# A change to a kernel

A Trainium2 kernel in raw Bass. Each change is traced through the code before it is run; then its result is given, and at the end why.

## The inputs

From the reference program:

~~~python
D_MODEL = 1024
BATCH = 1
SEQ = 512
DEPTH = 1
GRID_W = 64
CTX_LEN = 256
D_FF = 2816
MACARON_WEIGHT = 0.5
S5_WIDTH = 512
S5_GROUP = 16
S5_GROUPS = S5_WIDTH // S5_GROUP
S5_STATE = 64
GLA_HEADS = 4
GLA_DK = 64
GLA_DV = 128
GLA_KEY = GLA_HEADS * GLA_DK
GLA_VAL = GLA_HEADS * GLA_DV
GLA_GATE_RANK = 16
GLA_GATE_NORM = 16.0
GLA_CHUNK = 64
N_DIR = 2
N_BRANCH = 2
N_MOD = 9
RMS_EPS = 1e-6
D_IN = S5_WIDTH + 2 * GLA_KEY + 2 * GLA_VAL + N_DIR * GLA_GATE_RANK + N_BRANCH * D_MODEL
kernel_name = 'hybrid_s5_gla_macaron_dit_layer'
f32 = jnp.float32
~~~

The reference program's inputs, by name, type and shape:

~~~text
x: float32 [1, 512, 1024]
c: float32 [1, 1024]
ctx: float32 [1, 256, 1024]
c_ctx: float32 [1024]
ada_w: float32 [1, 1024, 9216]
ada_b: float32 [1, 9216]
ffn1_norm: float32 [1, 1024]
ffn1_w_gate: float32 [1, 1024, 2816]
ffn1_w_up: float32 [1, 1024, 2816]
ffn1_w_down: float32 [1, 2816, 1024]
mix_norm: float32 [1, 1024]
w_in: float32 [1, 1024, 4128]
s5_lambda_re: float32 [1, 2, 32, 64]
s5_lambda_im: float32 [1, 2, 32, 64]
s5_log_dt: float32 [1, 2, 32]
s5_b_re: float32 [1, 2, 32, 64, 16]
s5_b_im: float32 [1, 2, 32, 64, 16]
s5_c_re: float32 [1, 2, 32, 16, 64]
s5_c_im: float32 [1, 2, 32, 16, 64]
s5_d: float32 [1, 512]
s5_glu_w: float32 [1, 512, 512]
s5_glu_b: float32 [1, 512]
s5_out: float32 [1, 512, 1024]
gla_gate_up: float32 [1, 2, 16, 256]
gla_gate_b: float32 [1, 2, 256]
gla_norm: float32 [1, 512]
gla_out: float32 [1, 512, 1024]
w_o: float32 [1, 1024, 1024]
ffn2_norm: float32 [1, 1024]
ffn2_w_gate: float32 [1, 1024, 2816]
ffn2_w_up: float32 [1, 1024, 2816]
ffn2_w_down: float32 [1, 2816, 1024]
final_norm: float32 [1024]
~~~

## The kernel

This version passes the check below. Parts that the changes do not touch are left out, as marked.

~~~python
from contextlib import ExitStack
import math
import numpy as np
import concourse.bass as bass
from concourse import mybir
F32 = mybir.dt.float32
F32R = mybir.dt.float32r
I32 = mybir.dt.int32
ALU = mybir.AluOpType
ACT = mybir.ActivationFunctionType
AX = mybir.AxisListType
P = 128
D = 1024
KD = D // P
FF = 2816
NL, NC = 512, 256
NT = NL + NC
# ... lines 18 to 23 left out
NCH = NT // CH
# ... lines 25 to 28 left out
RANK = 16
LC = 64
GRID_W = 64
# ... lines 32 to 34 left out
SEG = 4
# ... lines 36 to 41 left out
    def __init__(self, jobs, tiles, side, late=False):
# ... lines 43 to 45 left out
    def gu(self, v):
        return self.jobs + v * self.step
    def side(self, v):
        return self.jobs + v * self.step + 1
# ... lines 50 to 55 left out
        self.reps, self.tiles, self.side, self.segs, self.units, self.jobs = reps, tiles, side, segs, units, jobs
        self.late = late
# ... lines 58 to 60 left out
        self.jseg = Seg(0, tiles, side, late).count
def _parts(spec):
    parts, segs, units, jobs = [], 0, 0, 0
    for reps, tiles, side, late in spec:
        p = Part(reps, tiles, side, late, segs, units, jobs)
        parts.append(p)
        segs, units, jobs = segs + reps, units + reps * p.useg, jobs + reps * p.jseg
# ... lines 68 to 76 left out
LAST_BANKS = (4, 6, 2, 0)
# ... lines 78 to 107 left out
def is_folded(g):
    return ADA_START < g < ADA_MIX
# ... lines 110 to 113 left out
def ada_summed(nth):
    return ADA_START if nth == 0 else None if nth == 1 else ADA_START + nth - 1
UNIT, JOB = {}, {}
# ... lines 117 to 141 left out
NADA = 9 * KD
# ... lines 143 to 233 left out
def build(nc, a, out):
# ... lines 235 to 238 left out
    u_scr = nc.dram_tensor("u_scr", [CH, GC, G, NCH], F32).ap()
# ... lines 240 to 242 left out
    def place(name, shape, dt, at=None):
        size = int(np.prod(shape[1:])) * 4
        off = top[0] if at is None else at
        t = nc.alloc_sbuf_tensor_at(name, shape, dt, offset=off)
        if at is None:
            top[0] += (size + 63) // 64 * 64
        assert off + size <= nc.sbuf_usable_end, (name, off + size)
        return t
    KB = 1024
    w_raw = place("w_raw", [P, SLOTS, 1024], F32)
    w_hi_at = top[0]
    w_hi = place("w_hi", [P, SLOTS, 1024], F32R)
# ... lines 255 to 262 stand in the diff
    ones = place("ones", [P, P], F32)
    vt = place("vt", [P, P], F32)
    mod = place("mod", [P, NADA, 2], F32)
# ... lines 266 to 275 left out
    dg5 = place("dg5", [P, G // 4], F32)
    strip_eye = place("strip_eye", [P, GC], F32)
    root = place("root", [P, NT // P], F32)
# ... lines 279 to 290 stand in the diff
    ada_at = (nc.sbuf_usable_end - 4 * (ADA_RING + 2) * D) // 64 * 64
    ada_w = place("ada_w", [P, ADA_RING, D], F32, at=ada_at)
    ada_acc = place("ada_acc", [P, 2, D], F32, at=ada_at + 4 * ADA_RING * D)
# ... lines 294 to 420 left out
    ps = nc.alloc_psum_tensor("ps", [P, 8, 512], F32)
    def lat(j):
        return ps[:, 2 * (j % 4), :]
    def ctx_(j):
        return ps[:, 2 * (j % 4) + 1, :]
# ... lines 426 to 438 left out
    def two(t, b):
        return t[:, 2 * b:2 * b + 2, :]
    def lam_p(c):
        return ps[:, 2 * c + 1, :].rearrange("p (k g) -> p k g", g=DG)
    def scan_part(c, shape):
        return ps[:, 5 + 2 * c, 0:int(np.prod(shape))].rearrange("p (k g) -> p k g", g=DG)
    def turned(c):
        return (lat, ctx_)[c % 2](MJ["yt", c // 2])
    def by_banks(part, f):
# ... lines 448 to 463 stand in the diff
        return ctx_(j)[:, 0:2 * KD].rearrange("p (t v) -> p t v", v=2)
    ADA_COL = 384
    HALF = [slice(0, NL // 2), slice(NL // 2, NL)]
    def rows_half(h):
        return ctx_(JOB["ffn2"] + 3 * h)[:, NL // 2:NL // 2 + 2]
    def ssq_half(c):
        return ctx_(JOB["ffn2"] + 3)[:, c]
# ... lines 471 to 486 left out
    with ExitStack() as es:
        def sem(name):
            return es.enter_context(nc.semaphore(name))
        job_done = sem("job_done")
# ... lines 491 to 510 left out
        ms_ok = sem("ms_ok")
        root_ok = sem("root_ok")
        root_inv = sem("root_inv")
        shift_ok = sem("shift_ok")
# ... lines 515 to 520 stand in the diff
        act_half_ok = sem("act_half_ok")
        sq_ok = sem("sq_ok")
        ssq_ok = sem("ssq_ok")
        rstd_ok = sem("rstd_ok")
# ... lines 525 to 549 left out
        dve_own = sem("dve_own")
# ... lines 551 to 643 left out
        def _(sp):
            def unit(n, src, view):
                s = n % 4 if isinstance(n, int) else None
                sp.wait_ge(w_split, n + 1)
                sp.dma_start(view, src).then_inc(w_here[s], 16)
# ... lines 649 to 666 left out
            def s5_batch(i):
                sp.wait_ge(s5_in_used, i + 1)
                gs = bass.ds(i * 8, 8)
                for d in range(NDIR):
                    for q, name in enumerate(("s5_b_re", "s5_b_im")):
                        src = a[name][0, d, gs].rearrange("g p c -> p g c")
                        sp.dma_start(bm[64 * q:64 * q + 64, d, :, :], src).then_inc(s5_in, 16)
                        sp.dma_start(bms[64 - 64 * q:128 - 64 * q, d, :, :], src).then_inc(s5_in, 16)
# ... lines 675 to 840 left out
        def _(pool):
# ... lines 842 to 849 left out
            def parts(s, cols, made):
# ... lines 851 to 853 left out
                pool.tensor_tensor(w_lo[:, s, 0:cols], w_raw[:, s, 0:cols], w_hi[:, s, 0:cols].bitcast(F32),
                                   ALU.subtract).then_inc(w_split, 1)
# ... lines 856 to 859 left out
            def split_low_rank(n):
# ... lines 861 to 863 left out
                src = w_raw[:, s, 0:c].rearrange("p (k c) -> p k c", k=KD)
                hi = w_hi[:, s, 0:c].rearrange("p (k c) -> p k c", k=KD)
                side = w_lo[:, s, 0:2 * c].rearrange("p (k h c) -> p h k c", k=KD, h=2)
                pool.tensor_scalar(hi, src, 1.0, 1.0, ALU.mult, ALU.mult).then_inc(hi_made, 1)
                pool.tensor_scalar(side[:, 1, :, :], src, 1.0, 1.0, ALU.mult, ALU.mult)
                pool.wait_ge(hi_made, n + 1)
                pool.tensor_tensor(side[:, 0, :, :], src, hi.bitcast(F32), ALU.subtract).then_inc(w_split, 1)
            def ffn(units, jobs, parts_, fresh):
                def seg(part, i):
                    js = Seg(jobs + part.jobs, part.tiles, part.side)
                    for v in range(part.useg):
# ... lines 875 to 880 left out
                        else:
# ... lines 882 to 884 left out
                            pool.wait_ge(job_done, i * part.jseg + (user + 1))
# ... lines 886 to 912 left out
            for b, (kind, n, i) in enumerate(BLOCKS):
# ... lines 914 to 916 left out
                if kind == "down":
                    src, hi, lo = raw_down(n, i), down_half(w_hi, b), down_half(w_lo, b)
                else:
                    src, hi, lo = block_source(n, i), half_of(w_hi, b), half_of(w_lo, b)
                pool.tensor_tensor(lo, src, hi.bitcast(F32), ALU.subtract).then_inc(block_lo, 1)
# ... lines 922 to 925 left out
        def _(pe):
            def split_mm(terms, between=None):
                last = None
                first = True
                for n, term in enumerate(terms):
                    if len(term) == 2:
                        pe.wait_ge(*term)
                        continue
                    sh, sl, moving = term
                    for q, (st, part) in enumerate(((sl, 0), (sh, 1), (sh, 0))):
                        for mv in moving:
                            last = pe.matmul(mv[2], st, mv[part], start=(first and q == 0),
                                             stop=(n == len(terms) - 1 and q == 2))
                        if between:
                            between(n, q)
                    first = False
                return last
# ... lines 943 to 1001 left out
            row_products(0, 0, KD - 1)
            turn_lambda()
            row_products(0, KD - 1)
# ... lines 1005 to 1011 stand in the diff
                    if v == 0:
                        pe.wait_ge(s5_in, i * (16 * 14) + 16 * 14)
                        for d in range(NDIR):
                            for q in range(2):
                                c = (2 * d + q) * P
                                transpose(ctx_(j)[:, c:c + P],
                                          c_in[:, d, q:q + 2, :].rearrange("p r s -> p (r s)"))
                    for g in range(4):
                        last = transpose(lat(j)[:, P * g:P * g + P], bp[:, g, :, :].rearrange("p s c -> p (s c)"))
                else:
                    lag0 = h % 2
                    for g in range(4):
# ... lines 1024 to 1029 stand in the diff
                    for v in range(ada_vecs(g)):
                        last = pe.matmul(cols[:, t, v:v + 1], ada_vec(g, v)[:, P * t:P * t + P], ones[:, 0:1],
                                         start=True, stop=True)
                return last
            def ada_sum(cols, g, n):
                t, v = n // 2, n % 2
                pe.matmul(cols[:, t, v:v + 1], ada_vec(g, v)[:, P * t:P * t + P], ones[:, 0:1], start=True, stop=True)
            def folded_sums(cols, g):
                pe.wait_ge(folded, folds_made(g))
                n = FOLD_BLOCKS
                for t in range(fold_width(g) // FOLDS // P):
                    last = pe.matmul(cols[:, n * t:n * t + n], ada_vec(g, 0)[:, P * t:P * t + P], fold_ones[:, :],
                                     start=True, stop=True)
                return last
# ... lines 1044 to 1085 left out
            def first_jobs(units, jobs):
                def part_hi(v, k, c):
                    wh, wl = wv((units + v) % 4, KD, P)
                    for r, st in enumerate((wl, wh)):
                        pe.matmul(lat(jobs + v)[:, c], st[:, k, :], h_hi[:, k, c], start=(k == 0 and r == 0), stop=False)
                def part_lo(v, k, c):
                    wh = wv((units + v) % 4, KD, P)[0]
# ... lines 1093 to 1117 left out
            def ffn(units, jobs, parts, n, norms, act_base):
                two = n == NT
                def seg(part, i):
                    tiles = part.tiles
                    u0 = units + part.units
                    un = i * part.useg + u0
# ... lines 1124 to 1143 stand in the diff
                        pe.wait_ge(w_split, un + (v + 5))
                        slot_free(js.gu(v))
                        joint_hi(v, 0)
                        for k in range(JOINT_FROM):
# ... lines 1148 to 1155 left out
                    for v in range(joint, 2 * tiles):
# ... lines 1157 to 1160 left out
                        s, j = (u0 + v) % 4, js.gu(v)
                        pe.wait_ge(w_split, un + (v + 5))
                        slot_free(j)
                        nth = part.segs + i
                        g = ada_summed(nth)
                        wh, wl = wv(s, KD, P)
                        terms = []
# ... lines 1168 to 1179 stand in the diff
                                if n == 0:
                                    slot_free(js.down(2))
# ... lines 1182 to 1199 stand in the diff
                        if k == 0:
                            if q == 0:
                                pe.wait_ge(w_split, un + (2 * tiles + v + 5))
# ... lines 1203 to 1211 stand in the diff
                    def lat_step(e, k):
                        v, q = e // part.per_down, e % part.per_down
                        j = js.down(e)
                        if k == 0:
                            if q == 0:
                                pe.wait_ge(w_split, un + (2 * tiles + v + 5))
                            slot_free(j)
                        wh, wl = wv((u0 + 2 * tiles + v) % 4, tiles, P * part.per_down)
# ... lines 1220 to 1225 left out
                    def ctx_step(e):
                        j = js.down_ctx(e)
                        slot_free(j)
                        wh, wl = wv((u0 + 2 * tiles + e // part.per_down) % 4, tiles, P * part.per_down)
# ... lines 1230 to 1236 left out
                    def act_here(k):
                        pe.wait_ge(act_lo_ok, i * SEG + (act_base + part.segs * SEG + k + 1))
                    ahead = 2 if part.side else 3
                    for k in range(tiles - 1):
                        act_here(k)
                        for e in range(ahead):
                            if two and part.segs + i == 0 and e == 2 and k == 0:
                                pe.wait_ge(gu_ok, tiles)
# ... lines 1245 to 1267 left out
            def tall_terms(name, q, j, toks, c=P):
                n = UNIT[name] + q
                wh, wl = wv(n % 4, KD, c)
                terms = []
                for k in range(KD):
                    mv = [(h_hi[:, k, 0:NL], h_lo[:, k, 0:NL], lat(j)[0:c, :])]
# ... lines 1274 to 1277 left out
            def tall_job(name, q, j, toks, c=P):
                pe.wait_ge(w_split, UNIT[name] + q + 5)
                wait_read(pe, j)
                split_mm(tall_terms(name, q, j, toks, c)).then_inc(job_done, 1)
            def input_part(p):
# ... lines 1283 to 1287 left out
                wh, wl = wv(n % 4, KD, P)
                split_mm([(wh[:, k, :], wl[:, k, :], [(h_hi[:, k, c], h_lo[:, k, c], lat(j)[:, 0:c.stop - c.start])])
                          for k in range(KD)]).then_inc(job_done, 1)
            def latents(name, q, j, c, k0, k1):
                wh, wl = wv((UNIT[name] + q) % 4, KD, c)
# ... lines 1293 to 1297 left out
            def contexts(name, q, j, c, k0, k1):
                wh, wl = wv((UNIT[name] + q) % 4, KD, c)
# ... lines 1300 to 1308 left out
            def low_rank_hi(k, o, c):
                side = wv(UNIT["glr"] % 4, KD, 4 * RANK)[1]
                pe.matmul(o, side[:, k, :], h_hi[:, k, c], start=(k == 0), stop=(k == KD - 1), skip_group_check=True)
            def low_rank_lo(k, o, c):
                wh = wv(UNIT["glr"] % 4, KD, 2 * RANK)[0]
# ... lines 1314 to 1617 left out
            def bank_free(kind, h, e=0):
# ... lines 1619 to 1622 left out
                bank = LAST_BANKS[i]
# ... lines 1624 to 1627 left out
            def last_down(h, e):
# ... lines 1629 to 1632 left out
                wh, wl = down_half(w_hi, b), down_half(w_lo, b)
# ... lines 1634 to 1678 left out
        def _(act):
            own = [0]
            def link(ins):
                own[0] += 1
                ins.then_inc(act_own, 1)
                act.wait_ge(act_own, own[0])
# ... lines 1685 to 1687 left out
            for name, n in rows:
                src = a[name]
                while len(src.shape) > 1:
                    src = src.rearrange("a b -> (a b)") if len(src.shape) == 2 else src.rearrange("a b c -> (a b c)")
                act.dma_start(vecs[r0:r0 + n, :], src.rearrange("(r p) -> r p", p=P)).then_inc(vec_in, 16)
# ... lines 1693 to 1707 left out
            act.activation(vt[:, :], lat(j)[:, 0:P], ACT.Copy).then_inc(slot_read[j % 4], 1)
            was_read(act, j)
            act.wait_ge(consts, 10)
            for v, row in enumerate((104, 112)):
                act.activation(cs[:, :, v], vt[:, row:row + 8], ACT.Silu)
                ins = act.activation(cs_wide[:, :, v], vt[:, row:row + 8], ACT.Silu)
            ins.then_inc(silu_c, 1)
# ... lines 1715 to 1718 left out
            for g in (1, 0):
                j = JOB[f"row{g}"]
                is_done(act, j)
                act.activation(ada_row[:, g, :], lat(j)[:, 0:256], ACT.Copy).then_inc(slot_read[j % 4], 1)
                was_read(act, j)
                act.sem_inc(row_ok, 1)
                if g == 1:
                    act.wait_ge(cols_ok, 1)
                    for k in range(PLAIN):
                        for c, v in ((slice(0, NL), 0), (slice(NL, NT), 1)):
                            ins = act.activation(scaled[:, k, c], scaled[:, k, c], ACT.Copy, scale=amul[:, 0, k, v:v + 1])
                        ins.then_inc(xn_ok, 1)
# ... lines 1731 to 1736 left out
            def s5_side(i, f, j):
                act.wait_ge(b_out, i * 64 + 16 * (f + 1))
                if f == 0:
                    cv = ctx_(j).rearrange("p (d q c) -> p d q c", d=NDIR, q=2)
                    for o, q, sg in ((cm, 0, nsgn), (cms, 1, sgn)):
                        act.activation(o[:, :, :, :].rearrange("p d g c -> p d (g c)"), cv[:, :, q, :], ACT.Copy,
                                       scale=sg[:, 0:1])
                act.activation(bt_sb[:, :, :].rearrange("p g c -> p (g c)"), lat(j), ACT.Copy)\
                    .then_inc(slot_read[j % 4], 1)
# ... lines 1746 to 1765 left out
            def fold_copies(g):
# ... lines 1767 to 1772 left out
                act.activation(fold_sb[64:P, 0:w], other[0:64, 0:w], ACT.Copy).then_inc(fold_copied, 1)
            def fold_copies_again(g):
                act.wait_ge(folded, folds_made(g) - 1)
                t, w = ada_vec(g, 0), fold_width(g) // 2
                for r in (0, 64):
                    act.activation(fold_sb[r:r + 32, 0:w], t[r + 32:r + 64, 0:w], ACT.Copy)
                    last = act.activation(fold_sb[r + 32:r + 64, 0:w], t[r:r + 32, w:2 * w], ACT.Copy)
                last.then_inc(fold_copied, 1)
            def ffn(jobs, parts, n, act_base, blocks_of_h=None, tile_hi=None):
                def seg(part, i):
                    js = Seg(jobs + part.jobs, part.tiles, part.side)
                    g = ADA_START + part.segs + i
# ... lines 1785 to 1793 stand in the diff
                                ada_tile(g, k)
                        if part.side:
                            j = js.side(2 * f)
                            act.wait_ge(job_done, (j + 1) + i * part.jseg)
                            s5_side(i, f, j)
# ... lines 1799 to 1811 stand in the diff
                            blocks_of_h(f)
                        if n == NT and part.segs == 0 and f == 0:
                            s5_trig()
                        if part.side and f % 2:
# ... lines 1816 to 1827 left out
            for k in range(KD):
                for c, v in ((slice(0, NL), 0), (slice(NL, NT), 1)):
                    ins = act.activation(h_hi[:, k, c], scaled[:, k, c], ACT.Identity, bias=mod[:, k, v:v + 1])
                ins.then_inc(h_hi_ok, 1)
# ... lines 1832 to 1868 left out
            def evac_tokens(j, dst, n, rows, scale=1.0):
                is_done(act, j)
                ins = act.activation(w_major(dst[:, 0:NL]), row_major(lat(j)[0:rows, :]), ACT.Copy, scale=scale)
                if n == NT:
                    ins = act.activation(dst[:, NL:NT], ctx_(j)[0:rows, 0:NC], ACT.Copy)
                ins.then_inc(slot_read[j % 4], 1)
# ... lines 1875 to 1883 left out
            src = lat(j)[0:64, :].rearrange("p (r w) -> p r w", w=GRID_W)
            act.activation(w_major(glr[0:64, 0:384]), src[:, :, 0:48], ACT.Copy)
            act.activation(w_major(glr[64:P, 0:P]), src[:, :, 48:64], ACT.Copy)
            act.activation(glr[64:P, P:384], ctx_(j)[0:64, 0:NC], ACT.Copy).then_inc(slot_read[j % 4], 1)
# ... lines 1888 to 1907 left out
            def take_v(t):
                j = JOB["vt"] + t
                is_done(act, j)
                act.activation(v_sb[:, t, :], lat(j), ACT.Copy).then_inc(slot_read[j % 4], 1)
# ... lines 1912 to 1917 left out
            def take_u(p):
# ... lines 1919 to 1922 left out
                act.activation(u_t[:, q, :, c], by_place[:, ::-1, :], ACT.Copy).then_inc(slot_read[j % 4], 1)
# ... lines 1924 to 1963 left out
            act.activation(r_sb[:, 0, :], lat(GJ["r", 0]), ACT.Copy).then_inc(slot_read[GJ["r", 0] % 4], 1)
            take_out(1)
            softplus(3)
            def take_r(b):
# ... lines 1968 to 1970 left out
                act.activation(r_sb[:, R_ORDER[b], :], lat(j), ACT.Silu).then_inc(slot_read[j % 4], 1)
# ... lines 1972 to 2176 left out
        def _(dve):
            own = [0]
            def link(ins):
                own[0] += 1
                ins.then_inc(dve_own, 1)
                dve.wait_ge(dve_own, own[0])
            TT, TS, STT = dve.tensor_tensor, dve.tensor_scalar, dve.scalar_tensor_tensor
# ... lines 2184 to 2319 left out
            def ada_bias(cols, g):
                t, n = slice(KD * g, KD * g + KD), ada_vecs(g)
                return TT(mod[:, t, 0:n], cols[:, :, 0:n], vt[:, t].unsqueeze(2).to_broadcast([P, KD, n]), ALU.add)
# ... lines 2323 to 2341 left out
            def sums_bias(cols, g):
                t = slice(KD * g, KD * g + KD)
                if ada_vecs(g) == 2:
                    for v in range(2):
                        last = TT(mod[:, t, v].rearrange("p (h t) -> p h t", h=2),
                                  cols[:, :].rearrange("p (t v h) -> p v h t", v=2, h=2)[:, v, :, :],
                                  vt[:, t].rearrange("p (h t) -> p h t", h=2), ALU.add)
                    return last
                return TT(mod[:, t, 0].rearrange("p (h t) -> p h t", h=4), cols[:, 0:KD].rearrange("p (t h) -> p h t", h=4),
                          vt[:, t].rearrange("p (h t) -> p h t", h=4), ALU.add)
# ... lines 2352 to 2394 left out
            def tiles_of_h(f_):
# ... lines 2396 to 2401 left out
                def add(bank, part, k, h, op=ALU.add, flip=False, last=False):
                    for b in range(2):
                        o, term = odd_bank(bank, b), h_part(part, k, h, b)
                        ins = TT(o, *((term, o) if flip else (o, term)), op)
# ... lines 2406 to 2438 left out
            def weight_sums(q):
# ... lines 2440 to 2448 left out
                TT(s3, a11, a21, ALU.subtract).then_inc(sum_ok, 1)
                TT(s1, a21, a22, ALU.add).then_inc(sum_ok, 1)
                dve.wait_ge(sum_ok, 4 * q + 2)
                TT(s2, s1, a11, ALU.subtract).then_inc(sum_ok, 1)
                dve.wait_ge(sum_ok, 4 * q + 3)
                TT(s4, a12, s2, ALU.subtract).then_inc(sum_ok, 1)
# ... lines 2455 to 2457 left out
            def low_ahead(b):
                if b < len(BLOCKS) and by_dve(*BLOCKS[b]):
                    _, q, i = BLOCKS[b]
                    dve.wait_ge(block_hi, b + 1)
                    TT(half_of(w_lo, b), sum_of(q, PRODUCTS[i]), half_of(w_hi, b).bitcast(F32), ALU.subtract).then_inc(sum_lo, 1)
            def st_group(q):
                m, up = q // 2, q % 2
                bank_a, bank_b, bank_c = (bank_of(q, n) for n in "abc")
                s1, s7, s2 = (part_sb[:, q % 2, n, :] for n in range(3))
                def gated(n):
# ... lines 2468 to 2473 left out
                    STT(val, val, 0.5, silu[:, t, HT * h:HT * h + HT], ALU.mult, ALU.mult).then_inc(gated_ok, 1)
                def low(n):
# ... lines 2476 to 2478 left out
                    TT(act_lo[:, f, c], val, act_hi[:, f, c].bitcast(F32), ALU.subtract).then_inc(gated_lo, 1)
# ... lines 2480 to 2521 left out
            def st_last():
# ... lines 2523 to 2531 left out
                def scaled_out(t, b, nth):
                    dve.wait_ge(out_turned, nth)
# ... lines 2534 to 2565 left out
            def ffn(jobs, parts, n, q, act_base):
                def seg(part, i):
                    tiles = part.tiles
                    js = Seg(jobs + part.jobs, tiles, part.side, part.late)
                    a0 = act_base + part.segs * SEG
                    def done(j):
                        dve.wait_ge(job_done, (j + 1) + i * part.jseg)
                    def read(j):
                        dve.wait_ge(slot_read[j % 4], (j // 4 + 1) + i * (part.jseg // 4))
                    nth = part.segs + i
                    ada = ((0, 3), (3, 6), (6, 8), (8, 8))
                    ada_here_now = q == 0 and 0 < nth < ADA_MIX - ADA_START
                    for f_ in range(tiles):
                        jg, ju = js.gu(2 * f_), js.gu(2 * f_ + 1)
                        if part.side:
                            if f_ == 0:
# ... lines 2582 to 2609 stand in the diff
                        dve.wait_ge(act_hi_ok, i * SEG + (a0 + f_ + 1))
                        TT(lo, up, hi.bitcast(F32), ALU.subtract).then_inc(act_lo_ok, 1)
                        dve.wait_ge(act_lo_ok, i * SEG + (a0 + f_ + 1))
                        dve.sem_inc(slot_read[ju % 4], 1)
                        if nth == 0 and q:
                            for k in range(*((0, 2), (4, 6), (7, 8), (8, 8))[f_]):
# ... lines 2616 to 2619 left out
                        if q == 0 and part.segs == 0:
                            for k in ((2, 3, 4), (5, 6), (7,), ())[f_]:
                                ada_add(ADA_START, k)
                            if f_ == 2:
                                s5_roots()
                            if f_ == 3:
                                s5_powers()
                        if part.side:
                            j = js.side(2 * f_ + 1)
# ... lines 2629 to 2634 stand in the diff
                                ada_add(ADA_START + nth, e)
                    assert not part.side or s5_n[0] == S5_LINKS
                    if q == 0 and nth < BATCHES:
                        s5_n[0] = 0
                        s5_input(nth)
                        s5_b(nth, 0)
                    for k in range(KD):
                        if part.late:
                            break
                        j = js.down(k)
# ... lines 2645 to 2653 stand in the diff
                        if ada_here_now and k == 3:
                            ada_add(ADA_START + nth, KD - 1)
                        if ada_here_now and k == 4:
                            fold(ADA_START + nth)
                        if ada_here_now and k == 5:
                            fold_again(ADA_START + nth)
# ... lines 2660 to 2663 left out
                    if part.late:
                        late_down(js)
                        return
                    if tiles == TAIL:
                        add_square(q + 1, KD - 1, n)
                    read(js.down(KD - 1))
# ... lines 2670 to 2675 stand in the diff
                    STT(x[:, k, c], lat(j)[:, 0:c.stop - c.start], mod[:, 16 + k, v:v + 1], x[:, k, c], ALU.mult, ALU.add)\
                        .then_inc(slot_read[j % 4], 1)
                scale_cols(1, 80)
                for k in range(KD):
                    token(k, slice(0, NL), 0, js.down(k))
# ... lines 2681 to 2696 left out
            def square_sum(k, part, whole, sq, made, done):
                dve.wait_ge(made, k + 1)
                if k == 0:
                    dve.tensor_copy(part, sq).then_inc(done, 1)
                else:
                    dve.wait_ge(done, k)
                    TT(part if k + 1 < KD else whole, part, sq, ALU.add).then_inc(done, 1)
# ... lines 2704 to 2707 left out
            def mixer_scaled(k):
                if k >= 2:
                    dve.wait_ge(h_ok, KD + k - 1)
                STT(gu[:, k % 2, 0:NL], x[:, k, 0:NL], amul[:, 1, k, 0:1], rstd_lat(), ALU.mult, ALU.mult).then_inc(xn_ok, 1)
            def mixer_low(k):
                dve.wait_ge(xn_ok, KD + k + 1)
                dve.wait_ge(h_hi_ok, KD + k + 1)
                STT(h_lo[:, k, 0:NL], gu[:, k % 2, 0:NL], mod[:, 24 + k, 0:1], h_hi[:, k, 0:NL].bitcast(F32),
                    ALU.add, ALU.subtract).then_inc(h_ok, 1)
            def norm_mixer():
# ... lines 2718 to 2729 left out
                def xn_ctx(k):
                    if k >= 2:
                        dve.wait_ge(hc_ok, k - 1)
                    STT(gu[:, k % 2, c], x[:, k, c], amul[:, 1, k, 1:2], rstd_ctx(), ALU.mult, ALU.mult).then_inc(xnc_ok, 1)
                xn_ctx(0)
                for k in range(KD):
# ... lines 2736 to 2739 left out
                    STT(h_lo[:, k, c], gu[:, k % 2, c], mod[:, 24 + k, 1:2], h_hi[:, k, c].bitcast(F32),
                        ALU.add, ALU.subtract).then_inc(hc_ok, 1)
            def scaled_tile(k, j):
                for b, c, v in ((0, slice(0, 384), 0), (1, slice(384, NL), 0), (1, slice(NL, NT), 1)):
                    rs = both(j, 384)[:, b, c.start - 384 * b:c.stop - 384 * b]
                    ins = STT(scaled[:, k, c], x[:, k, c], amul[:, 0, k, v:v + 1], rs, ALU.mult, ALU.mult)
                ins.then_inc(xn_ok, 1)
# ... lines 2747 to 2749 left out
            for k in range(KD):
                j = JOB["x"] + k
                is_done(dve, j)
                dve.tensor_copy(x[:, k, :].rearrange("p (b c) -> p b c", b=2), both(j, 384)).then_inc(slot_read[j % 4], 1)
# ... lines 2754 to 2776 left out
            for k in range(KD):
                dve.wait_ge(h_hi_ok, k + 1)
                for c, v in ((slice(0, NL), 0), (slice(NL, NT), 1)):
                    ins = STT(h_lo[:, k, c], scaled[:, k, c], mod[:, k, v:v + 1], h_hi[:, k, c].bitcast(F32),
                              ALU.add, ALU.subtract)
                ins.then_inc(h_ok, 1)
# ... lines 2783 to 2795 left out
            def cumulate(p):
# ... lines 2797 to 2805 left out
                TT(g_d[:, :].rearrange("p (c t) -> p c t", t=LC), gv[:, :, last:last + 1].to_broadcast([P, 12, LC]),
                   gv, ALU.subtract).then_inc(z_d, 1)
# ... lines 2808 to 2814 left out
            def masked(p):
# ... lines 2816 to 2820 left out
                for hp in range(2):
                    ins = dve.copy_predicated(at_sb[:, hp, :, :],
# ... lines 2823 to 2826 left out
            def states(p):
                d = p % 2
                order = (4, 5, 0, 1, 2, 3) if d == 0 else (5, 4, 3, 2, 1, 0)
                nth = 0
# ... lines 2831 to 3107 left out
~~~

## The check

Each version is built for the chip and then run in the instruction-level simulator with its race detector on. The run must end, and the outputs must be finite and agree with the reference within bounds. A version can fail by a data race, a semaphore race, a deadlock, NaN or inf, wrong values, a read of memory that it has not written, or a refusal by the build. The simulator fills memory that was never written with NaN and refuses most reads of bytes that still belong to an earlier tile.

## Change 1, to the kernel above

~~~diff
--- before.py
+++ after.py
@@ -255,8 +255,8 @@
     w_lo_at = top[0]
     w_lo = place("w_lo", [P, SLOTS, 1024], F32R)
     h_at = top[0]
-    h_hi = place("h_hi", [P, KD, NT], F32R)
-    h_lo = place("h_lo", [P, KD, NT], F32R)
+    h_pair = place("h_pair", [P, 2, KD, NT], F32R)
+    h_hi, h_lo = h_pair[:, 0, :, :], h_pair[:, 1, :, :]
     x_at = top[0]
     x = place("x", [P, KD, NT], F32)
     ident = place("ident", [P, P], F32)
@@ -279,12 +279,13 @@
     decay = place("decay", [P, 2, 12], F32)
     oms = place("oms", [P, 16], F32)
     scratch_at = top[0]
-    act_hi = place("act_hi", [P, SEG, NT], F32R)
-    act_lo = place("act_lo", [P, SEG, NT], F32R)
+    act_pair = place("act_pair", [P, 2, SEG, NT], F32R)
+    act_hi, act_lo = act_pair[:, 0, :, :], act_pair[:, 1, :, :]
     silu = place("silu", [P, 2, NT], F32)
     fold_at = top[0]
     gu = place("gu", [P, 2, NT], F32)
     fold_sb = place("fold_sb", [P, D], F32, at=fold_at)
+    half_sum = place("half_sum", [P, 2, NC], F32, at=fold_at + 4 * KB)
     ssq = place("ssq", [P, NT], F32)
     rstd_w = place("rstd_w", [P, NT // P, P], F32)
     s5_at = top[0] - 2 * NT * 4
@@ -448,16 +449,16 @@
         return part.late and f == part.tiles - 1
     def both(j, n):
         return ps[:, 2 * (j % 4):2 * (j % 4) + 2, 0:n]
-    def down_banks(j, two_banks):
-        if two_banks:
-            return [(both(j, 384)[:, b, :], slice(384 * b, 384 * b + 384)) for b in range(2)]
-        return [(lat(j), slice(0, NL))]
+    def tokens(j):
+        return ps[:, 2 * (j % 4):2 * (j % 4) + 2, :].rearrange("p b c -> p (b c)")[:, 0:NT]
+    def ctx_half(j, part):
+        return ctx_(j)[:, NC * part:NC * part + NC]
     def ada_cols(j, c0=0):
         return lat(j)[:, c0:c0 + 2 * KD].rearrange("p (t v) -> p t v", v=2)
     def ada_vec(g, v):
         return ada_acc[:, v + ada_acc0(g), :]
     def ada_sum_cols(j):
-        return lat(j)[:, ADA_COL:ADA_COL + 2 * KD]
+        return ctx_(j)[:, ADA_COL:ADA_COL + 2 * KD]
     def ada_ctx_cols(j):
         return ctx_(j)[:, ADA_COL:ADA_COL + 2 * KD].rearrange("p (t v) -> p t v", v=2)
     def ada_late(j):
@@ -515,6 +516,7 @@
         silu_c = sem("silu_c")
         cols_ok = sem("cols_ok")
         gu_ok = sem("gu_ok")
+        gate_summed = sem("gate_summed")
         act_hi_ok = sem("act_hi_ok")
         act_lo_ok = sem("act_lo_ok")
         gu_half_ok = sem("gu_half_ok")
@@ -1005,7 +1007,7 @@
             pe.wait_ge(row_ok, 2)
             turn_row(0, 3)
             keep_busy(5)
-            def s5_side(i, v, j):
+            def s5_side(i, v, j, g):
                 h = v // 2
                 pe.wait_ge(bp_ok, i * 8 + (v + 1))
                 if v % 2 == 0:
@@ -1024,6 +1026,8 @@
                         last = pe.matmul(lat(j)[STRIP * g:STRIP * g + GC, 0:P], bb[:, h % 2, 4 * (h // 2) + g, :],
                                          cp[:, h % 2, g, lag0:lag0 + 8, :].rearrange("p s c -> p (s c)"),
                                          start=True, stop=True)
+                if g:
+                    last = folded_sums(ada_sum_cols(j), g)
                 last.then_inc(job_done, 1)
             def ada_sums(cols, g):
                 for t in range(KD):
@@ -1124,20 +1128,34 @@
                     js = Seg(jobs + part.jobs, tiles, part.side, part.late)
                     def slot_free(j):
                         pe.wait_ge(slot_read[j % 4], j // 4 + i * (part.jseg // 4))
+                    def pair_step(j, wh, wl, hi, lo, pair, first, final, between=None):
+                        def mm(q, o, st, mv, start, stop):
+                            ins = pe.matmul(o, st, mv, start=start, stop=stop)
+                            if between and q is not None:
+                                between(q)
+                            return ins
+                        mm(None, ctx_(j), wh, pair, first, False)
+                        mm(0, ctx_half(j, 0), wl, hi[:, NL:NT], False, final)
+                        mm(None, lat(j), wl, hi[:, 0:NL], first, False)
+                        mm(1, lat(j), wh, lo[:, 0:NL], False, False)
+                        return mm(2, lat(j), wh, hi[:, 0:NL], False, final)
+                    def pair_job(j, wh, wl, between=None):
+                        for k in range(KD):
+                            last = pair_step(j, wh[:, k, :], wl[:, k, :], h_hi[:, k, :], h_lo[:, k, :], h_pair[:, :, k, NL:NT], k == 0, k == KD - 1,
+                                             (lambda r: between(k, r)) if between else None)
+                        return last
                     joint = 2 if two and part.segs + i == 0 else 0
                     def joint_hi(v, k):
                         pe.wait_ge(h_hi_ok, KD * norms + k + 1)
                         wh, wl = wv((u0 + v) % 4, KD, P)
                         for r, st in enumerate((wl, wh)):
-                            for q in range(2):
-                                pe.matmul((lat, ctx_)[q](js.gu(v))[:, 0:384], st[:, k, :],
-                                          h_hi[:, k, 384 * q:384 * q + 384], start=(k == 0 and r == 0), stop=False)
+                            for o, c in ((lat(js.gu(v)), slice(0, NL)), (ctx_half(js.gu(v), 0), slice(NL, NT))):
+                                pe.matmul(o, st[:, k, :], h_hi[:, k, c], start=(k == 0 and r == 0), stop=False)
                     def joint_lo(v, k):
                         pe.wait_ge(h_ok, KD * norms + k + 1)
                         wh = wv((u0 + v) % 4, KD, P)[0]
-                        for q in range(2):
-                            last = pe.matmul((lat, ctx_)[q](js.gu(v))[:, 0:384], wh[:, k, :],
-                                             h_lo[:, k, 384 * q:384 * q + 384], start=False, stop=(k == KD - 1))
+                        pe.matmul(lat(js.gu(v)), wh[:, k, :], h_lo[:, k, 0:NL], start=False, stop=(k == KD - 1))
+                        last = pe.matmul(ctx_half(js.gu(v), 1), wh[:, k, :], h_lo[:, k, NL:NT], start=False, stop=(k == KD - 1))
                         if k == KD - 1:
                             last.then_inc(job_done, 1)
                     for v in range(joint):
@@ -1168,12 +1186,7 @@
                         for k in range(KD):
                             if v == 0 and part.segs == 0:
                                 terms.append((h_ok, KD * norms + k + 1))
-                            if two:
-                                mv = [(h_hi[:, k, 384 * q:384 * q + 384], h_lo[:, k, 384 * q:384 * q + 384],
-                                       (lat, ctx_)[q](j)[:, 0:384]) for q in range(2)]
-                            else:
-                                mv = [(h_hi[:, k, 0:NL], h_lo[:, k, 0:NL], lat(j))]
-                            terms.append((wh[:, k, :], wl[:, k, :], mv))
+                            terms.append((wh[:, k, :], wl[:, k, :], [(h_hi[:, k, 0:NL], h_lo[:, k, 0:NL], lat(j))]))
                         if two and nth == 0 and v == 2 * tiles - 1:
                             def sums_between(k, r):
                                 n = 3 * (k - 2) + r
@@ -1182,18 +1195,18 @@
                                     pe.wait_ge(acc_ok, ada_added(ADA_START, KD))
                                 if 0 <= n < 2 * KD:
                                     ada_sum(ada_ctx_cols(js.gu(v - 1)), ADA_START, n)
-                            last = split_mm(terms, sums_between)
+                            last = pair_job(j, wh, wl, sums_between)
+                        elif two:
+                            last = pair_job(j, wh, wl)
                         else:
                             last = split_mm(terms)
-                        if two and nth and g and v == 1:
-                            last = folded_sums(ada_sum_cols(j), g)
                         if not two and nth == 0 and v == 2 * tiles - 1:
                             pe.wait_ge(acc_ok, ada_added(ADA_MIX + 1, KD))
                             last = ada_sums(ada_late(j), ADA_MIX + 1)
                         last.then_inc(job_done, 1)
                         if part.side:
                             slot_free(js.side(v))
-                            s5_side(i, v, js.side(v))
+                            s5_side(i, v, js.side(v), ada_summed(nth) if v == 1 else None)
                     def down_step(e, k):
                         v, q = e // 2, e % 2
                         j = js.down(e)
@@ -1203,9 +1216,12 @@
                             slot_free(j)
                         wh, wl = wv((u0 + 2 * tiles + v) % 4, tiles, 256)
                         c = slice(P * q, P * q + P)
-                        for r, (st, mv) in enumerate(((wl, act_hi), (wh, act_lo), (wh, act_hi))):
-                            for bank, cols in down_banks(j, two):
-                                last = pe.matmul(bank, st[:, k, c], mv[:, k, cols], start=(k == 0 and r == 0),
+                        if two:
+                            last = pair_step(j, wh[:, k, c], wl[:, k, c], act_hi[:, k, :], act_lo[:, k, :], act_pair[:, :, k, NL:NT],
+                                             k == 0, k == tiles - 1)
+                        else:
+                            for r, (st, mv) in enumerate(((wl, act_hi), (wh, act_lo), (wh, act_hi))):
+                                last = pe.matmul(lat(j), st[:, k, c], mv[:, k, 0:NL], start=(k == 0 and r == 0),
                                                  stop=(k == tiles - 1 and r == 2))
                         if k == tiles - 1:
                             last.then_inc(job_done, 1)
@@ -1785,9 +1801,11 @@
                     for f in range(part.tiles):
                         jg, ju = js.gu(2 * f), js.gu(2 * f + 1)
                         dst, src = silu[:, f % 2, 0:n], lat(jg)
+                        act.wait_ge(job_done, (jg + 1) + i * part.jseg)
                         if n == NT:
-                            dst, src = dst.rearrange("p (b c) -> p b c", b=2), both(jg, 384)
-                        act.wait_ge(job_done, (jg + 1) + i * part.jseg)
+                            act.activation(dst[:, 0:NL], src, ACT.Silu)
+                            act.wait_ge(gate_summed, i * SEG + (part.segs * SEG + f + 1))
+                            dst, src = dst[:, NL:NT], half_sum[:, 0, :]
                         act.activation(dst, src, ACT.Silu).then_inc(slot_read[jg % 4], 1)
                         if n == NT and ADA_START < g < ADA_MIX:
                             for k in ((0, 1), (2,), (3, 4), (5, 6))[f]:
@@ -1799,13 +1817,13 @@
                             s5_out(i, f, (slot_read[j % 4], (j // 4 + 1) + i * (part.jseg // 4)))
                         dst, src = act_hi[:, f, 0:n], lat(ju)
                         if n == NT:
-                            dst, src = dst.rearrange("p (b c) -> p b c", b=2), both(ju, 384)
+                            src = tokens(ju)
                         if blocks_of_h and f == SEG - 1:
                             tile_hi(1)
                         if by_banks(part, f):
                             act.wait_ge(gu_half_ok, 1)
-                            act.activation(*(t[:, 0, :] for t in (dst, src)), ACT.Copy).then_inc(act_half_ok, 1)
-                            dst, src = (t[:, 1, :] for t in (dst, src))
+                            act.activation(*(t[:, 0:NL] for t in (dst, src)), ACT.Copy).then_inc(act_half_ok, 1)
+                            dst, src = (t[:, NL:NT] for t in (dst, src))
                         act.wait_ge(gu_ok, i * SEG + (act_base + part.segs * SEG + f + 1))
                         act.activation(dst, src, ACT.Copy).then_inc(act_hi_ok, 1)
                         if blocks_of_h:
@@ -2582,28 +2600,31 @@
                                 read(js.side(0))
                                 dve.sem_inc(s5_in_used, 1)
                             s5_c(i, f_)
+                        if n == NT:
+                            done(jg)
+                            sum_halves(jg, 0).then_inc(gate_summed, 1)
                         read(jg)
                         done(ju)
                         hi, lo, sl, up = act_hi[:, f_, 0:n], act_lo[:, f_, 0:n], silu[:, f_ % 2, 0:n], lat(ju)
                         if n == NT:
-                            hi, lo, sl = (t.rearrange("p (b c) -> p b c", b=2) for t in (hi, lo, sl))
-                            up = both(ju, 384)
-                        if q == 0 and ada_summed(nth) and f_ == (0 if nth else tiles - 1):
-                            if is_folded(ada_summed(nth)):
-                                sums_bias(ada_sum_cols(ju), ada_summed(nth))
-                            else:
-                                ada_bias(ada_ctx_cols(jg), ada_summed(nth))
+                            up = tokens(ju)
+                            link(sum_halves(ju, 1))
+                        if q == 0 and nth == 0 and f_ == tiles - 1:
+                            ada_bias(ada_ctx_cols(jg), ada_summed(nth))
                         if q and nth == 0 and f_ == tiles - 1:
                             ada_bias(ada_late(ju), ADA_MIX + 1)
                         if by_banks(part, f_):
-                            up_a, sl_a = up[:, 0, :], sl[:, 0, :]
+                            up_a, sl_a = up[:, 0:NL], sl[:, 0:NL]
                             STT(up_a, up_a, 0.5, sl_a, ALU.mult, ALU.mult).then_inc(gu_half_ok, 1)
-                            up_b, sl_b = up[:, 1, :], sl[:, 1, :]
-                            STT(up_b, up_b, 0.5, sl_b, ALU.mult, ALU.mult).then_inc(gu_ok, 1)
+                            up_b, sl_b = up[:, NL:NT], sl[:, NL:NT]
+                            STT(up_b, half_sum[:, 1, :], 0.5, sl_b, ALU.mult, ALU.mult).then_inc(gu_ok, 1)
                             dve.wait_ge(gu_half_ok, 1)
                             dve.wait_ge(act_half_ok, 1)
-                            TT(lo[:, 0, :], up_a, hi[:, 0, :].bitcast(F32), ALU.subtract)
-                            hi, lo, up = hi[:, 1, :], lo[:, 1, :], up_b
+                            TT(lo[:, 0:NL], up_a, hi[:, 0:NL].bitcast(F32), ALU.subtract)
+                            hi, lo, up = hi[:, NL:NT], lo[:, NL:NT], up_b
+                        elif n == NT:
+                            STT(up[:, 0:NL], up[:, 0:NL], 0.5, sl[:, 0:NL], ALU.mult, ALU.mult)
+                            STT(up[:, NL:NT], half_sum[:, 1, :], 0.5, sl[:, NL:NT], ALU.mult, ALU.mult).then_inc(gu_ok, 1)
                         else:
                             STT(up, up, 0.5, sl, ALU.mult, ALU.mult).then_inc(gu_ok, 1)
                         dve.wait_ge(gu_ok, i * SEG + (a0 + f_ + 1))
@@ -2629,6 +2650,8 @@
                             if f_ + 1 < SEG:
                                 s5_b(i, f_ + 1)
                             done(j)
+                            if f_ == 0 and ada_summed(nth):
+                                sums_bias(ada_sum_cols(j), ada_summed(nth))
                             s5_lags(i, f_, j, lambda: read(j))
                         if ada_here_now:
                             for e in ((0,), (1, 2), (3, 4), (5, 6))[f_]:
@@ -2645,9 +2668,13 @@
                         done(j)
                         g = 24 * q + 16 + k
                         if n == NT:
-                            for src, c, v in ((lat(j)[:, 0:384], slice(0, 384), 0), (ctx_(j)[:, 0:NL - 384], slice(384, NL), 0),
-                                              (ctx_(j)[:, NL - 384:384], slice(NL, NT), 1)):
-                                ins = STT(x[:, k, c], src, mod[:, g, v:v + 1], x[:, k, c], ALU.mult, ALU.add)
+                            c = slice(NL, NT)
+                            half = STT(x[:, k, c], ctx_half(j, 0), mod[:, g, 1:2], x[:, k, c], ALU.mult, ALU.add)
+                            own[0] += 1
+                            half.then_inc(dve_own, 1)
+                            STT(x[:, k, 0:NL], lat(j), mod[:, g, 0:1], x[:, k, 0:NL], ALU.mult, ALU.add)
+                            dve.wait_ge(dve_own, own[0])
+                            ins = STT(x[:, k, c], ctx_half(j, 1), mod[:, g, 1:2], x[:, k, c], ALU.mult, ALU.add)
                         else:
                             ins = STT(x[:, k, 0:NL], lat(j), mod[:, g, 0:1], x[:, k, 0:NL], ALU.mult, ALU.add)
                         ins.then_inc(slot_read[j % 4], 1)
@@ -2670,6 +2697,8 @@
                 for part in parts:
                     for i in range(part.reps):
                         seg(part, i)
+            def sum_halves(j, n):
+                return dve.tensor_reduce(half_sum[:, n, :], ctx_(j).rearrange("p (h c) -> p c h", h=2), AX.X, ALU.add)
             def late_down(js):
                 def token(k, c, v, j):
                     is_done(dve, j)
~~~

### Trace

1. Hunks in order.
- `h_pair` and `act_pair` replace separate hi/lo tensors. `half_sum` [P,2,256] is placed at `fold_at + 4 * KB`.
- `tokens` and `ctx_half` replace `down_banks`. `ada_sum_cols` moves to the ctx bank.
- `gate_summed` is a new semaphore.
- PE `s5_side` gets `g` and now issues `folded_sums`. `pair_step` and `pair_job` are new. `joint_hi`/`joint_lo` use 512 + 256 columns.
- PE down steps use `pair_step` when `two`.
- ACT splits silu into a lat part and a `half_sum` part, with a wait on `gate_summed` between them. `act_hi` reads `tokens(ju)`.
- DVE runs `sum_halves(jg, 0)` before `read(jg)` and `sum_halves(ju, 1)` after `done(ju)`. `up` splits at NL.
- DVE moves `sums_bias` to the side job. Down evacuation takes three STTs with a count on `dve_own`.

2. SBUF. `h_pair` holds 2·8·768·4 = 49152 bytes per partition, which equals the two old tensors. `act_pair` holds 24576, also unchanged. `gu` is 6144 bytes, `fold_sb` takes the first 4096, and `half_sum` takes 2·256·4 = 2048, so it covers bytes 4096 to 6144 exactly. It misses `fold_sb`. The printed writers of `gu` (`mixer_scaled`, `xn_ctx`) belong to the mixer norm on the same DVE queue, after the last use of `half_sum`.

3. Does `pair_step` compute the right sum? `ctx_(j)` receives wh·[hi | lo] over 512 columns. `ctx_half(j, 0)` then adds wl·hi, so half 0 + half 1 = wh·hi + wl·hi + wh·lo. The lat bank gets wl·hi, wh·lo and wh·hi. With k = 0 the whole-bank matmul starts the ctx bank, and the lat matmul with wl starts the lat bank. The output is 512 fp32, one bank. The moving operand has free dims 2×256 against a 512-wide output; the counts agree, and the printed lines do not show how the builder compares them.

4. `joint_lo` writes `ctx_half(..., 1)` with `start=False` and no start of its own. Does it add onto stale data? The Trainium skill's PSUM page says `first_mm` clears the bits of the whole 2 KiB bank in the written quadrants. `joint_hi` at k = 0 starts on half 0, so half 1 has clear bits and the first lo product overwrites. The later ones add. Nothing else starts in that bank, which closes it.

5. `ada_sum` for segment 0 writes cols 384 to 400 of `ctx_(js.gu(v - 1))`, now inside half 1 of the gate job. Could it overwrite before the sum? At n == 0, PE runs `slot_free(js.down(2))`. Without side jobs the gate is job 22 and down(2) is job 26, both slot 2, value 26 // 4 = 6, which requires job 22 read. Its `slot_read` increment is on the second silu, after ACT's `gate_summed` wait, hence after DVE's reduction. Callback counts: `between(q)` fires three times per k, so n covers 0..15 over k = 2..7. Nothing is lost.

6. `half_sum` hazards. ACT reads row 0 after `gate_summed`, and DVE rewrites it only after `read(jg)` of the previous tile. Row 1 is written under `link`, which waits for completion before the STT reads it. Both are ordered. `tensor_reduce` takes one PSUM input and writes fp32 to SBUF, legal for VectorE; its argument order cannot be compared with another printed call.

7. Down evacuation. `half` increments `dve_own` to own[0]; the lat STT follows; then `dve.wait_ge(dve_own, own[0])` precedes the second ctx STT on `x[:, k, c]`. The read-after-write is ordered and the count stays consistent with `link`.

8. The new `gate_summed` handshake in a segment without side jobs, f = 0. ACT waits for job jg, runs the lat silu, and waits for `gate_summed`. DVE has `done(jg)`, sums, increments, then `read(jg)`. ACT resumes with the second silu and increments `slot_read`. This is not circular. Values: ACT waits for `i * SEG + (part.segs * SEG + f + 1)`, and DVE increments once per tile, so segment 0 reaches 1..4.

9. Same handshake in the first segment with `part.side`, f = 0. The ACT order is:
- `act.activation(dst[:, 0:NL], src, ACT.Silu)`
- `act.wait_ge(gate_summed, i * SEG + (part.segs * SEG + f + 1))`
- the second silu
- only then `if part.side:` with `j = js.side(2 * f)` and `s5_side(i, f, j)`, whose last activation carries `.then_inc(slot_read[j % 4], 1)`.

The DVE order for f_ == 0 is:
- `read(js.side(0))`
- `dve.sem_inc(s5_in_used, 1)`
- `s5_c(i, f_)`
- then the new `done(jg)` and `sum_halves(jg, 0).then_inc(gate_summed, 1)`.

`read(js.side(0))` waits for `slot_read[j % 4]` to reach j // 4 + 1, which counts side job 0 itself.

10. Can another increment release DVE? Side(0) is `jobs + 1`, directly behind gate gu(0). Its slot counter advances once per evacuated job, and for this job the increment is on ACT's `bt_sb` copy. The next job in that slot needs PE `slot_free` at the same count first. Nothing else supplies it. Can an older increment release ACT? If s segments of four tiles came before, `gate_summed` is 4s and ACT requires 4s + 1. That increment belongs to this very tile, behind DVE's blocked wait. So ACT waits for DVE's sum and DVE waits for ACT's S5 evacuation.

11. Does a side part run with n == NT? DVE launches `s5_input(nth)` and `s5_b(nth, 0)` under `q == 0`, and the FFN with q == 0 is the one where `ada_here_now` pairs with ACT's `n == NT and ADA_START < g < ADA_MIX`. The side jobs consume those batches and now carry `ada_summed(nth)`. The S5 side work therefore belongs to the NT-wide FFN. In the old order DVE's `read(js.side(0))` needed nothing that DVE does behind that read, since ACT's silu waited for `job_done` alone.

12. Remaining place: `folded_sums(ada_sum_cols(j), g)` in side job v == 1. At h = 0 the odd branch writes `lat(j)` only, so ctx cols 384 to 392 or 400 are free. `sums_bias` reads after `done(j)` and before `s5_lags` with its `read(j)`. No conflict appears, and it lies behind the block anyway.

13. Weighing. Data layout, accumulation bits, aliasing and segment 0 hold. The cycle in steps 9 and 10 is certain on every schedule, since both engines keep queue order: ACT on `gate_summed` and DVE on side(0)'s `slot_read`. PE then stalls on slots. A builder refusal of the 2×256 moving shape or of the reduction call would come earlier, but no printed line supports one. The forecast is a hang at the first tile of the first side segment.

Verdict before the run: it deadlocks (chance of passing: 4 in 100).

### Result

The version deadlocked.

~~~text
DeadlockException: Deadlock detected!
simulate(): machine quiescent with 24 timeline(s) still parked — deadlock:
  Core 0: DVE waits for ACT, ACT waits for DVE.
  Core 0: DVE is stuck at I-12790 (EventSemaphore, just before kernel.py:2311): slot_read1 (Sem102) is 8 and must be >= 9. ACT I-10678 (Activation, kernel.py:1760) would add 1, but comes 6 instructions after I-10669, where ACT is stuck; 85 more instructions would add to it.
  Core 0: ACT is stuck at I-10669 (Activation, kernel.py:1809): gate_summed (Sem153) is 4 and must be >= 5. DVE I-12798 (TensorReduce, kernel.py:2701) would add 1, but comes 5 instructions after I-12790, where DVE is stuck; 17 more instructions would add to it.
  Core 0: PE is stuck at I-2587 (Mat
~~~

## Trying a fix

Steps 9 and 10: DVE is at `read(js.side(0))` (slot_read1 8, needs 9), ACT at `gate_summed` (4, needs 5). The gate sum must precede that read. Also, `folded_sums` now rides only on side jobs, so a tail without them, likely segment 5, loses its sum; a freed gate bank can hold it.

~~~diff
--- before.py
+++ after.py
@@ -1201,4 +1201,7 @@
                         else:
                             last = split_mm(terms)
+                        if two and nth and g and not part.side and v == 1:
+                            slot_free(js.gu(0) + 4)
+                            last = folded_sums(ada_sum_cols(js.gu(0)), g)
                         if not two and nth == 0 and v == 2 * tiles - 1:
                             pe.wait_ge(acc_ok, ada_added(ADA_MIX + 1, KD))
@@ -2596,4 +2599,7 @@
                     for f_ in range(tiles):
                         jg, ju = js.gu(2 * f_), js.gu(2 * f_ + 1)
+                        if n == NT:
+                            done(jg)
+                            sum_halves(jg, 0).then_inc(gate_summed, 1)
                         if part.side:
                             if f_ == 0:
@@ -2601,7 +2607,4 @@
                                 dve.sem_inc(s5_in_used, 1)
                             s5_c(i, f_)
-                        if n == NT:
-                            done(jg)
-                            sum_halves(jg, 0).then_inc(gate_summed, 1)
                         read(jg)
                         done(ju)
@@ -2612,4 +2615,6 @@
                         if q == 0 and nth == 0 and f_ == tiles - 1:
                             ada_bias(ada_ctx_cols(jg), ada_summed(nth))
+                        if q == 0 and nth and ada_summed(nth) and not part.side and f_ == 0:
+                            sums_bias(ada_sum_cols(jg), ada_summed(nth))
                         if q and nth == 0 and f_ == tiles - 1:
                             ada_bias(ada_late(ju), ADA_MIX + 1)
~~~

The reduction needs only gate job 0, which PE issues before side job 0, so ACT passes `gate_summed` and reaches the S5 copies. In the tail, PE waits for the gate's silu, reuses its bank, and DVE reads the sums before `gu_ok`; the first down step follows `act_here(0)`. Unprinted S5 waits, the late tail's layout and faults in segments not yet reached remain the risk. Chance of passing: 70 in 100.

The patched version deadlocked.

~~~text
DeadlockException: Deadlock detected!
simulate(): machine quiescent with 23 timeline(s) still parked — deadlock:
  Core 0: DVE waits for ACT, ACT waits for PE, PE waits for DVE.
  Core 0: DVE is stuck at I-12796 (EventSemaphore, just before kernel.py:2314): slot_read1 (Sem102) is 8 and must be >= 9. ACT I-10682 (Activation, kernel.py:1763) would add 1, but comes 3 instructions after I-10679, where ACT is stuck; 85 more instructions would add to it.
  Core 0: ACT is stuck at I-10679 (EventSemaphore, just before kernel.py:1761): job_done (Sem100) is 33 and must be >= 34. PE I-2590 (Matmult, kernel.py:1045) would add 1, but comes 3 instructions after I-2587, where PE is stuck; 342 more instructions would add to it.
  Core 0: PE is stuck at I-2587 (Matmult, kernel.py:1045): folded (Sem132) is 0 and must be >= 2. DVE I-12995 (TensorTensor, kernel.py:2355) would add 1, but comes 122 instruction
~~~

### A second try, on top of the first

The first fault is gone: ACT passed `gate_summed`; a second one that it hid now shows. ACT wants `job_done` 34, the count for side job 33, the segment's side(0). PE, inside that job, waits for `folded` 2, though `s5_side` got None at v == 0. The change named its new argument `g`, and `for g in range(4)` in `s5_side` rebinds it to 3, so `if g:` always holds and `folded_sums` runs for g = 3. DVE's fold lies 122 or more instructions on (the message is cut there), behind its wait for slot_read1 9, which ACT supplies after side(0). The argument needs a name that neither loop binds; renaming it keeps the loops and the caller's arguments, and also gives v == 1 the right vector. No other printed argument of the change is rebound so.

~~~diff
--- before.py
+++ after.py
@@ -1008,5 +1008,5 @@
             turn_row(0, 3)
             keep_busy(5)
-            def s5_side(i, v, j, g):
+            def s5_side(i, v, j, summed):
                 h = v // 2
                 pe.wait_ge(bp_ok, i * 8 + (v + 1))
@@ -1027,6 +1027,6 @@
                                          cp[:, h % 2, g, lag0:lag0 + 8, :].rearrange("p s c -> p (s c)"),
                                          start=True, stop=True)
-                if g:
-                    last = folded_sums(ada_sum_cols(j), g)
+                if summed:
+                    last = folded_sums(ada_sum_cols(j), summed)
                 last.then_inc(job_done, 1)
             def ada_sums(cols, g):
~~~

With the argument intact, side(0) and the whole first side segment issue no folded sums, so ACT and DVE advance; later ones wait only for folds made in the preceding segment, as the old code did. DVE reads matching columns after side(1). The tail's reused gate bank has not yet been reached, and the late part's left-out lines could still hide a race or a wait. Chance of passing: 74 in 100.

The patched version passed the check.

The run confirms both repairs together: the moved sum and the renamed argument cure the two deadlocks (the patched version was not run on a chip). No run tested the tail hunk alone, and its need rests on left-out lines. There PE waits for the gate's silu before the folded sums. Renaming the two loop variables in `s5_side` would have served as well. The first try's claim that ACT "reaches the S5 copies" did not hold in its run: ACT stopped at the wait for `job_done` 34, ahead of the first copy.

## Why change 1 failed

The rule that decides the first fault comes from the code: the increment that each wait needs lies behind the other wait. Before the change ACT's silu waited only for `job_done`, so no reduction on DVE stood between ACT and the S5 copies. The Trainium skill states that the ScalarE and VectorE queues are strict FIFO, so a chip would hang too (not run).

The second fault follows from Python's scoping: a `for` loop binds its variable in the whole function, so a parameter of that name holds the loop's last value afterwards. Before the change `s5_side` had no such parameter, and nothing read `g` after the loops. The folded sums stood in the caller under `nth and g and v == 1`, where `g` was still the value from `ada_summed`.

The trace in hindsight. Steps 9 and 10 decided the first fault: they named both waits and the increment behind each.

Step 12 is false: "No conflict appears". It took the folded sums to run at v == 1 alone, but the rebound `g` brought them into side(0) too, where the transposes fill ctx columns 0 to 511. Had the wait for `folded` been met, the sums would have overwritten that bank from column 384. Nor did all of them lie "behind the block": PE reached the call in side(0) while ACT and DVE stood.

Step 13's "PE then stalls on slots" is false as well. The first message already had PE at I-2587, which the second message shows as the wait for `folded`. Both faults thus stood at once, and the first repair alone could not pass.

Step 11's answer, that the side part runs at this width, is borne out by the stuck pair. No step asked what becomes of the folded sums in a part without side jobs; the patched version keeps them there.

To carry over. When a change adds a wait on one engine for a result of another, list what that other engine waits for ahead of the producing instruction, in each variant of the loop body, and check that none of it comes from behind the new wait. When a parameter is added to a helper, check that no loop or assignment inside rebinds its name before its last use.
